# A change to a kernel

A Trainium2 kernel in raw Bass. Each change is traced through the code before it is run; then its result is given, and at the end why.

## The inputs

From the reference program:

~~~python
D_MODEL = 1024
BATCH = 1
SEQ = 1024
DEPTH = 1
ML_H = 4
ML_HD = D_MODEL // 8
ML_W = ML_H * ML_HD
ML_CONV = 4
ML_CHUNK = 64
ATT_H = 8
ATT_KV = 2
ATT_HD = 64
ATT_W = ATT_H * ATT_HD
WINDOW = 128
ATT_BLOCK = WINDOW
ROPE_THETA = 10000.0
MIX_W = ML_W + ATT_W
IN_COLS = 4 * ML_W + 2 * ML_H + ATT_W + 2 * ATT_KV * ATT_HD
D_FF = 2816
FFN_CONV = 3
N_MOD = 6
RMS_EPS = 1e-6
HEAD_DIM = 64
N_Q_HEADS = 8
N_KV_HEADS = 2
Q_PER_KV = N_Q_HEADS // N_KV_HEADS
ATTN_WIDTH = N_Q_HEADS * HEAD_DIM
KV_WIDTH = N_KV_HEADS * HEAD_DIM
ROPE_PAIRS = HEAD_DIM // 4
Q_BLOCK = 128
POOL_WINDOWS = (2, 4, 8, 16)
N_POOL_GROUPS = len(POOL_WINDOWS)
POOL_WIDTH = D_MODEL - ATTN_WIDTH
POOL_GROUP_DIM = POOL_WIDTH // N_POOL_GROUPS
MIX_WIDTH = ATTN_WIDTH + POOL_WIDTH
IN_WIDTH = ATTN_WIDTH + 2 * KV_WIDTH + POOL_WIDTH
D_FF_2 = ((8 * D_MODEL // 3 + 255) // 256) * 256
GRID_W = 64
EPS = 1e-6
_drawn_inputs = setup_inputs
def setup_inputs(seed=0):
    out = dict(first_inputs(seed))
    for name, value in second_inputs(seed + 1).items():
        if name != "x":
            out[name + "_2"] = value
    return out
def setup_inputs(seed=0):
    import zlib
    import numpy as np
    out = dict(_drawn_inputs(seed))
    spreads = {}
    factors = {'pre_mix_g': 3.751,
     'ml_conv_b': 8.0,
     'ml_i_b': 200.0,
     'ml_norm_g': 7.46,
     'attn_sinks': 8.0,
     'attn_norm_g': 4.042,
     'post_mix_g': 3.787,
     'pre_ffn_g': 2.773,
     'ffn_conv_b': 6.994,
     'post_ffn_g': 3.962,
     'norm1_g_2': 2.774,
     'q_norm_g_2': 8.0,
     'k_norm_g_2': 8.0,
     'pool_b_2': 6.442,
     'pool_scale_2': 3.127,
     'norm2_g_2': 7.709}
    for name, (base, spread) in spreads.items():
        noise = np.random.default_rng([zlib.crc32(name.encode()), seed]).standard_normal(out[name].shape)
        drawn = base * np.exp(spread * noise) if base else spread * noise
        out[name] = __import__('jax').numpy.asarray(drawn.astype(out[name].dtype))
    for name, factor in factors.items():
        out[name] = (out[name] * factor).astype(out[name].dtype)
    return out
~~~

## The kernel

This version passes the check below. Parts that the changes do not touch are left out, as marked.

~~~python
import math
from contextlib import ExitStack
import concourse.bass as bass
from concourse import mybir
F32 = mybir.dt.float32
F32R = mybir.dt.float32r
ALU = mybir.AluOpType
ACT = mybir.ActivationFunctionType
AX = mybir.AxisListType
P = 128
D = 1024
T = 1024
DK = D // P
NB = T // P
HALF = 512
FF = 2816
FT = FF // P
ML_H = 4
ML_W = ML_H * P
GATE_COL = 4 * ML_W
# ... lines 21 to 30 left out
N_FF = 3 * FT
# ... lines 32 to 69 left out
        self.eng, self.sem, self.n, self.box = eng, sem, start[0], start
# ... lines 71 to 80 left out
def block_kernel(nc, a, out):
    ctx = ExitStack()
    with ctx:
        def sb(name, shape, dt=F32):
            return ctx.enter_context(nc.sbuf_tensor(name, shape, dt))
        sems, cleared = {}, []
        def sem(name):
            if name not in sems:
                sems[name] = cleared.pop() if cleared else ctx.enter_context(nc.semaphore(name))
            return sems[name]
# ... lines 91 to 97 left out
        identF = sb("identF", [P, P])
# ... lines 99 to 102 left out
        causal = sb("causal", [P, P])
# ... lines 104 to 109 left out
        with nc.sbuf_tensor("row_hi", [P, RING * D], F32) as row_hi:
            pass
        whi = sb("whi", [P, RING, D], F32R)
        with nc.sbuf_tensor("row_lo", [P, RING * D], F32) as row_lo:
            pass
        wlo = sb("wlo", [P, RING, D], F32R)
        with nc.sbuf_tensor("chunk_work", [P, DK * T], F32) as chunk_work:
            pass
        hhi = sb("hhi", [P, DK, T], F32R)
        with nc.sbuf_tensor("lead_work", [P, DK * T], F32) as lead_work:
# ... lines 120 to 125 left out
        with nc.sbuf_tensor("arena_lead", [P, (FREE_KB - 32 - ATT_KB) * 256], F32), \
             nc.sbuf_tensor("query_operand", [P, ATT_KB * 256], F32R) as att_r, \
             nc.sbuf_tensor("hid_hi", [P, 4, T], F32R) as hidhi, \
             nc.sbuf_tensor("hid_lo", [P, 4, T], F32R) as hidlo:
            pass
        arena = sb("arena", [P, FREE_KB * 256])
        def ar(kb, *shape):
            n = 1
            for s in shape:
                n *= s
            v = arena[:, kb * 256:kb * 256 + n]
            if len(shape) == 2:
                return v.rearrange("p (a b) -> p a b", b=shape[1])
            return v
        ps = [ctx.enter_context(nc.psum_tensor(f"ps{i}", [P, T], F32)) for i in range(4)]
        up, down = ps[0:2], ps[2:4]
# ... lines 142 to 144 left out
        q_parts = nc.dram_tensor("query_parts", (P, NB, 4, 2, P), F32, kind="Internal").ap()
# ... lines 146 to 149 left out
        s_dve, s_pool = sem("dve_step"), sem("pool_step")
# ... lines 151 to 189 left out
        def ff_source(w, base, wg, wv, v0, wd):
            r = w.off - base
            if r < 4:
                kind, pair = r, 0
            elif r >= N_FF - 2:
                kind, pair = 4 + r - (N_FF - 2), FT - 2
            else:
                g, kind = (r - 4) // 6, (r - 4) % 6
# ... lines 198 to 302 left out
        par_turned, par_copied, c_done = sem("params_turned"), sem("params_copied"), sem("c_turned")
        x_turned, x_copied, x_squared, x_summed = sem("x_turned"), sem("x_copied"), sem("x_squared"), sem("x_summed")
        squares, x_sums = lead_work[:, :].rearrange("p (k t) -> p k t", t=T), up[0][:, :]
# ... lines 306 to 325 left out
        class Norm:
# ... lines 327 to 346 left out
            def act(self, act):
# ... lines 348 to 357 left out
                for k in range(DK):
                    act.wait_ge(self.scaled, last * DK + k + 1)
                    if self.shift is None:
                        ins = nc.scalar.activation(hhi[:, k, :], cbuf[:, k % 2, :], ACT.Copy)
                    else:
                        ins = nc.scalar.activation(hhi[:, k, :], cbuf[:, k % 2, :], ACT.Identity, bias=self.shift(k))
# ... lines 364 to 373 left out
            def dve(self, dve):
                src, y, last = self.src, self.y, self.rounds - 1
# ... lines 376 to 389 left out
                for k in range(DK + 1):
# ... lines 391 to 396 left out
                    if k >= 1:
                        j = k - 1
                        dve.wait_ge(self.op_hi, j + 1)
                        if self.shift is None:
                            ins = nc.vector.tensor_tensor(hlo[:, j, :], cbuf[:, j % 2, :],
                                                          hhi[:, j, :].bitcast(F32), ALU.subtract)
                        else:
                            ins = nc.vector.scalar_tensor_tensor(
# ... lines 405 to 410 left out
        with nc.Block("setup") as block:
            @block.gpsimd
            def _(pool):
# ... lines 414 to 436 left out
            def _(sp):
# ... lines 438 to 458 left out
                for g in range(2):
                    src = a["w_in"][0].rearrange("(k p) c -> p k c", p=P)[:, :, GATE_COL + 4 * g:GATE_COL + 4 * g + 4]
# ... lines 461 to 464 left out
            def _(pe):
# ... lines 466 to 502 left out
            def _(act):
# ... lines 504 to 509 left out
                for name, k in PAR_ROWS:
                    if not name.startswith("pad"):
                        src = srcs[name] if name in srcs else a[name].rearrange("a (j p) -> (a j) p", p=P)
# ... lines 513 to 533 left out
            def _(dve):
# ... lines 535 to 562 left out
        class HalfNorm:
# ... lines 564 to 596 left out
            def square(self, act, r, k, h, src):
# ... lines 598 to 602 left out
                nc.scalar.activation(cbuf[:, self.slot(r, k), tok], src[:, tok], ACT.Square).then_inc(self.squared[r], 1)
# ... lines 604 to 620 left out
            def rstd(self, r, h):
                return self.sums(0, h) if r < self.rounds - 1 else cbuf[:, 2, half(h)]
            def act_rstd(self, act, r, h):
# ... lines 624 to 627 left out
                act.wait_ge(self.log_done, self.logs)
# ... lines 629 to 646 left out
            def dve_operands(self, dve, h, ks):
                tok, n0 = half(h), h * DK
                for k in ks:
                    if k == 0:
                        dve.wait_ge(self.rstd_done[-1], h + 1)
                    if k < DK:
                        if k >= 2:
                            dve.wait_ge(self.op_lo, n0 + k - 1)
                        nc.vector.scalar_tensor_tensor(out=cbuf[:, k % 2, tok], in0=self.src[:, k, tok], scalar=self.gain(k),
                                                       in1=self.rstd(self.rounds - 1, h), op0=ALU.mult,
                                                       op1=ALU.mult).then_inc(self.scaled, 1)
                    if k >= 1:
                        j = k - 1
                        dve.wait_ge(self.op_hi, n0 + j + 1)
                        if self.shift is None:
                            ins = nc.vector.tensor_tensor(hlo[:, j, tok], cbuf[:, j % 2, tok],
                                                          hhi[:, j, tok].bitcast(F32), ALU.subtract)
                        else:
                            ins = nc.vector.scalar_tensor_tensor(
                                out=hlo[:, j, tok], in0=cbuf[:, j % 2, tok], scalar=self.shift(j),
                                in1=hhi[:, j, tok].bitcast(F32), op0=ALU.add, op1=ALU.subtract)
                        ins.then_inc(self.op_lo, 1)
            def act_operands(self, act, h, ks):
                tok = half(h)
                for k in ks:
                    act.wait_ge(self.scaled, h * DK + k + 1)
                    if self.shift is None:
                        ins = nc.scalar.activation(hhi[:, k, tok], cbuf[:, k % 2, tok], ACT.Copy)
                    else:
                        ins = nc.scalar.activation(hhi[:, k, tok], cbuf[:, k % 2, tok], ACT.Identity, bias=self.shift(k))
                    ins.then_inc(self.op_hi, 1)
            def park(self, sp):
                for h in range(2):
                    sp.wait_ge(self.x_sum, (h + 1) * DK)
                    sp.dma_start(x_park[:, :, half(h)], self.src[:, :, half(h)]).then_inc(self.parked, 16)
            def pe_quad(self, pe, w, early=None):
# ... lines 683 to 687 left out
                for h in range(2):
                    tok = half(h)
                    for k in range(DK):
# ... lines 691 to 695 left out
                        for t in range(2):
                            s, o = (w + t) % RING, quad[t][:, tok]
                            ws = slice(k * P, (k + 1) * P)
# ... lines 699 to 714 left out
        qk, vt = ar(0, DK, T), ar(32, ML_H, T)
        hml = qk[:, 0:ML_H, :]
        cos_1, sin_1, turned_sin = ar(48, T), ar(52, T), ar(56, T)
        late_row = [ar(48 + 4 * i, D) for i in range(3)]
        late_acc = [ar(60, D), ar(64, D)]
# ... lines 720 to 723 left out
        row_z, row_i, row_a, row_w, row_m, row_c = (
            arena[0:ML_H, kb * 256:kb * 256 + T] for kb in (32, 36, 40, 44, 60, 64))
        col_space = gateF[:, :, :].rearrange("p a b -> p (a b)")
        cols = col_space[:, 0:P].rearrange("p (a c h) -> p a c h", a=4, h=ML_H)
# ... lines 728 to 733 stand in the diff
        tables_in, raw_copied, rotated, rope_step = (sem("rope1_" + x) for x in ("tables", "copied", "rotated", "steps"))
        query_hi, query_lo = sem("query_hi"), sem("query_lo")
        hi_stored = [sem("query_hi_stored0"), sem("query_hi_stored1")]
        query_hi_of = [ar(16, T).bitcast(F32R), ar(20, T).bitcast(F32R)]
# ... lines 738 to 741 left out
        gate_sum, gate_row, rows_stored = sem("gate_sum"), sem("gate_rows"), sem("gate_rows_stored")
        g_dve, g_act, g_pe = sem("gates_vector"), sem("gates_scalar"), sem("gates_turned")
# ... lines 744 to 755 left out
        def in_sp(sp):
# ... lines 757 to 759 left out
            for t in range(4, N_IN + 4):
# ... lines 761 to 768 left out
                if t == N_IN + 2:
                    sp.wait_ge(rows_stored, 16)
                    sp.wait_ge(late_reduced, 6 - ADA_FIRST)
                    for c in range(0, NB, 2):
# ... lines 773 to 778 stand in the diff
            for hf in range(2):
                tok = slice(hf * HALF, (hf + 1) * HALF)
                for k in range(DK):
# ... lines 782 to 786 left out
            def rotate(n):
# ... lines 788 to 791 left out
                for hf in range(2):
                    tok = slice(hf * HALF, (hf + 1) * HALF)
                    mm = nc.tensor.matmul(down[0][:, tok], rotA[:, :], cbuf[:, t % 4, tok], start=True, stop=True)
                mm.then_inc(rotated, 1)
            for t in range(2, N_IN):
                pe.wait_ge(up_free, t + 1)
                product(pe, up[t % 2], At(t))
                if 2 <= t <= 6:
                    rotate(t - 2)
                if t == 6:
                    pe.wait_ge(g_act, 5)
                    for i, row in enumerate((row_i, row_z, row_w, row_m)):
                        for c in range(NB):
                            at = (i * NB + c) * ML_H
                            nc.tensor.transpose(gates_out[:, at:at + ML_H], row[:, c * P:(c + 1) * P],
                                                identF[0:ML_H, 0:ML_H])
                    for h in range(ML_H):
                        mm = nc.tensor.matmul(gates_out[:, P + h * NB:P + (h + 1) * NB], selF[:, h, :],
                                              chunks(row_w)[:, :, P - 1], start=True, stop=True)
# ... lines 811 to 816 left out
        def in_act(act):
            norm_mix.act(act)
            act.wait_ge(gate_loaded, 32)
            nc.scalar.activation(gateR[:, 0, :, :], gateF[:, :, :], ACT.Copy).then_inc(gate_hi, 1)
            for t in range(2):
                split_hi(act, At(t + AHEAD))
            for t in range(N_IN):
                if t >= 2:
                    split_hi(act, At(t + AHEAD))
                if 4 <= t < 8:
# ... lines 827 to 831 left out
                    nc.scalar.activation(query_hi_of[n % 2], cbuf[:, (t - 2) % 4, :], ACT.Copy).then_inc(query_hi, 1)
                multiplied(act, At(t))
                c, acc, kind = cbuf[:, t % 4, :], up[t % 2][:, :], kind_of(t)
                if kind == "qkv":
                    if t >= 4:
                        act.wait_ge(spilled[t % 4], 16)
                    nc.scalar.activation(c, acc, ACT.Copy).then_inc(up_free, 1)
                    act.wait_ge(up_free, t + 3)
                    act.sem_inc(raw_copied, 1)
                elif kind == "conv":
# ... lines 842 to 847 left out
                                         bias=par_col("ml_conv_b", t - 6)).then_inc(tap, 1)
                    act.wait_ge(up_free, t + 3)
                    nc.scalar.activation(qk[:, t - 6, :], c, ACT.Silu).then_inc(conv, 1)
# ... lines 851 to 856 stand in the diff
                    act.wait_ge(conv, 8)
                    nc.scalar.activation(c, acc, ACT.Sigmoid).then_inc(up_free, 1)
# ... lines 859 to 864 left out
                if t == 2:
                    act.wait_ge(g_dve, 4)
                    nc.scalar.activation(row_a, row_a, ACT.Exp, scale=-1.0).then_inc(g_act, 1)
                    act.wait_ge(g_act, 1)
                    nc.scalar.activation(row_a, row_a, ACT.Ln, bias=onesF[0:ML_H, 0:1]).then_inc(g_act, 1)
                if t == 5:
                    act.wait_ge(g_dve, 12)
                    nc.scalar.activation(row_w, row_w, ACT.Exp).then_inc(g_act, 1)
                    nc.scalar.activation(row_z, row_z, ACT.Exp).then_inc(g_act, 1)
                    nc.scalar.activation(row_m, row_m, ACT.Exp, scale=-1.0).then_inc(g_act, 1)
        def in_dve(dve):
            n = [0]
            def link(ins):
                ins.then_inc(g_dve, 1)
# ... lines 879 to 901 left out
            def gates_scans():
                dve.wait_ge(g_act, 2)
# ... lines 904 to 922 left out
            for t in range(N_IN):
# ... lines 924 to 942 left out
                if t == 7:
                    dve.wait_ge(g_pe, 1)
                    nc.vector.tensor_copy(cols[:, :, :, :].rearrange("p a c h -> p (a c h)"),
                                          gates_out[:, 0:P])
                    nc.vector.tensor_copy(decay[:, :, :].rearrange("p h c -> p (h c)"),
                                          gates_out[:, P:P + ML_H * NB]).then_inc(g_dve, 1)
# ... lines 949 to 963 left out
        def in_pool(pool):
# ... lines 965 to 970 left out
            def query(n):
                t = n + 2
                c, hi = cbuf[:, t % 4, :], query_hi_of[n % 2]
                pool.wait_ge(query_hi, n + 1)
                nc.gpsimd.tensor_tensor(c.bitcast(F32R), c, hi.bitcast(F32), ALU.subtract).then_inc(query_lo, 1)
                store_query(pool, n, 0, hi.bitcast(F32), hi_stored[n % 2])
                pool.wait_ge(query_lo, n + 1)
                store_query(pool, n, 1, c, spilled[t % 4])
# ... lines 979 to 986 stand in the diff
        n_up[0] += N_IN
        def heads(v, width=P):
            return v.rearrange("p (h t) -> p h t", t=width)
        VA = P + 1
        work_at = [0]
        def work(*shape):
            n, at = math.prod(shape), work_at[0]
# ... lines 994 to 1008 stand in the diff
        rows_in = [sem(f"chunk_rows{i}") for i in range(NB // 2)]
        c_scaled_by = sem("chunk_scale")
        gate_in, kv_in = [sem("chunk_gates0"), sem("chunk_gates1")], [sem("chunk_key_in"), sem("chunk_value_in")]
# ... lines 1012 to 1020 stand in the diff
            for i in (2, 3):
                sp.wait_ge(spilled[i], 48)
                sp.dma_start(cbuf[:, i, :], spill[:, i + 2, :]).then_inc(kv_in[i - 2], 16)
            for i in range(2):
                sp.wait_ge(spilled[i], 64)
            sp.wait_ge(used, N_IN)
# ... lines 1027 to 1037 stand in the diff
                    pool.wait_ge(c_update, c - 1)
                nc.gpsimd.tensor_tensor(value_w[c % 2], value_tok[c % 2],
                                        cols[:, 1, c, :].unsqueeze(2).to_broadcast([P, ML_H, VA]),
                                        ALU.mult).then_inc(c_values, 1)
            def gains_of(c):
                pool.wait_ge(gate_in[c % 2], 16 * (c // 2 + 1))
                nc.gpsimd.tensor_tensor(gate_tok[c % 2], gate_tok[c % 2],
                                        par_col("ml_norm_g", 0, 4).unsqueeze(2).to_broadcast([P, ML_H, P]),
                                        ALU.mult).then_inc(c_gain, 1)
            pool.wait_ge(g_dve, 13)
# ... lines 1048 to 1073 stand in the diff
                w = weights_[c % 2]
                for h in range(ML_H):
# ... lines 1076 to 1085 stand in the diff
                act.wait_ge(c_var, 2 * c + 2)
                nc.scalar.activation(v, v, ACT.Ln, bias=eps, scale=1.0 / P).then_inc(c_log, 1)
                act.wait_ge(c_log, c + 1)
                nc.scalar.activation(v, v, ACT.Exp, scale=-0.5).then_inc(c_rstd, 1)
# ... lines 1090 to 1095 left out
            for c in range(NB):
                if c + 1 < NB:
                    exponentials(c + 1)
                if 2 <= c < 6:
                    keys.act_key(act, (c - 2) // 2, c % 2)
# ... lines 1101 to 1103 left out
                rstd(c)
        def chunk_pe(pe, keys):
            def turn(c):
# ... lines 1107 to 1109 left out
                for h in range(ML_H):
                    nc.tensor.transpose(ps_k[:, h, :], qk[:, 4 + h, tok(c)], identF[:, :])
                    nc.tensor.transpose(ps_v[:, h, :], vt[:, h, tok(c)], identF[:, :])
                    mm = nc.tensor.matmul(ps_s[:, h, :], qk[:, 4 + h, tok(c)], qk[:, h, tok(c)], start=True, stop=True)
                mm.then_inc(c_turned, 1)
            def update(c):
# ... lines 1116 to 1146 stand in the diff
            pe.wait_ge(g_dve, 13)
            pe.wait_ge(up_free, N_IN)
            turn(0)
            turn(1)
            pe.wait_ge(up_free, N_IN + 2)
            update(0)
            for c in range(NB):
# ... lines 1154 to 1160 stand in the diff
            pe.wait_ge(kv_in[1], 16)
# ... lines 1162 to 1245 stand in the diff
            scale(NB - 1)
            gated(NB - 1)
        cos_t, sin_t = ar(40, T), ar(44, T)
        gflat = gateR[:, :, :, :].rearrange("p i a b -> p (i a b)")
        hflat, lflat = hhi[:, :, :].rearrange("p k t -> p (k t)"), hlo[:, :, :].rearrange("p k t -> p (k t)")
        def attention(name, full, stage, ka, va):
# ... lines 1252 to 1254 left out
            ptile = ML_H * P
# ... lines 1256 to 1277 left out
            names = ["keys", "klo", "zeros", "vturned", "vhi", "vlo", "scores", "stat", "neg_max", "exp", "recip", "scaled",
                     "turned", "p_hi", "p_lo", "pv", "out"]
            names += ["out_copy"] if full else ["sum", "band", "sinks", "sink_arg"]
            S = {x: sem(f"{name}_{x}") for x in names}
            sink_neg, sink_pos = down[1][:, HALF:HALF + 8], down[1][:, HALF + 8:HALF + 16]
            class Keys:
                def act_key(self, act, g, r):
                    nc.scalar.activation(khh[64 * r:64 * r + 64, g, pad:kn], ka[64 * g:64 * g + 64, :],
                                         ACT.Copy).then_inc(S["keys"], 1)
# ... lines 1287 to 1291 left out
                def act_values(self, act):
                    act.wait_ge(S["vturned"], 1)
                    nc.scalar.activation(vall[:, pad // P:, :, 64:128], self.turned(), ACT.Copy).then_inc(S["vhi"], 1)
# ... lines 1295 to 1297 left out
                def pool_key(self, pool, g):
                    pool.wait_ge(S["keys"], 2 * g + 2)
                    nc.gpsimd.tensor_tensor(klo[0:64, g, pad:kn], ka[64 * g:64 * g + 64, :],
                                            khh[64 * g:64 * g + 64, g, pad:kn].bitcast(F32), ALU.subtract).then_inc(S["klo"], 1)
                    pool.wait_ge(S["klo"], g + 1)
# ... lines 1303 to 1306 left out
                def dve_keys(self, dve, g):
                    dve.wait_ge(S["keys"], 2 * g + 2)
# ... lines 1309 to 1319 left out
            ps_t = down[0]
# ... lines 1321 to 1364 left out
            parts = 4 if full else 1
            q_in = [[sem(f"{name}_queries{j}_{b}") for b in range(2)] for j in range(parts)]
            first_block = At(0)
            with nc.Block(name) as block:
                @block.sync
                def _(sp):
                    def fetch(n):
                        q = qsts[n.off % 2].rearrange("p j s t -> p (j s t)").bitcast(F32)
                        w = 1024 // parts
                        src = q_parts[:, bass.ds(n.val(), 1), :, :, :].rearrange("p n j s t -> p (n j s t)")
# ... lines 1375 to 1377 left out
                        for j in range(parts):
                            if full and n.off == 0 and n.i is None:
                                lead.sp_query(sp, j)
                            sp.dma_start(q[:, j * w:(j + 1) * w], src[:, j * w:(j + 1) * w]).then_inc(q_in[j][n.off % 2], 16)
# ... lines 1382 to 1387 left out
                def _(act):
                    def exponentials(n, e):
# ... lines 1390 to 1393 left out
                        if full:
                            nc.scalar.activation(prob[sl], up[sl][:, :], ACT.Exp, scale=SC, bias=st[:, sl, 4:5],
                                                 accum_out=st[:, sl, 8:9]).then_inc(S["exp"], 1)
                        else:
                            for r in range(4):
                                nc.scalar.activation(prob[sl][:, r * wk:(r + 1) * wk], up[sl][:, r * wk:(r + 1) * wk],
                                                     ACT.Exp, scale=SC, bias=st[:, sl, 4 + r:5 + r],
                                                     accum_out=st[:, sl, 8 + r:9 + r])
# ... lines 1402 to 1428 left out
                    def take_out(n, gr, g):
                        act.wait_ge(S["pv"], gr.val(add=1))
                        for half in range(2):
                            o_ = ps_o[side(gr)][0:64, :].rearrange("p (j s t) -> p j s t", s=2, t=P)[:, :, half, :]
                            ins = nc.scalar.activation(qa[64 * half:64 * half + 64, 2 * g:2 * g + 2, tokens(n)], o_,
# ... lines 1434 to 1441 left out
                def _(pool):
# ... lines 1443 to 1467 left out
                def _(pe):
                    def scores(n, e, first=False):
# ... lines 1470 to 1482 left out
                        else:
                            mask = 0 if n.off == 0 and n.i is None else 1
                            keys = bass.ds(n.val(P), 2 * P)
# ... lines 1486 to 1497 left out
                    def turn(n, e):
                        u, sl = unit(n, e), e % 2
                        pe.wait_ge(S["scaled"], u.val(add=1))
                        for h in range(2):
                            ge(pe, S["p_lo"], At(2 * u.off + h, u.i, 2 * u.per), -1)
                            for k in range(4):
                                src = prob[sl][:, (4 * h + k) * P:(4 * h + k + 1) * P] if full else \
# ... lines 1505 to 1508 left out
                    def values(gr, g, last, keys=range(nkc)):
                        if keys[0] == 0:
                            pe.wait_ge(S["p_lo"], last.val(2, 2))
                            ge(pe, S["out"], gr, -1 if full else 0)
                        if not full:
                            pe.wait_ge(S["band"], gr.half(1, 1))
                        o_ = ps_o[side(gr)]
                        for k in keys:
                            if full:
                                v = vall[:, k, g, :]
                                nc.tensor.matmul(o_, v, pths[g][:, k, :], start=(k == 0), stop=False,
                                                 skip_group_check=True)
                                mm = nc.tensor.matmul(o_[0:64, :], v[:, 64:128], ptls[g][:, k, :], start=False,
                                                      stop=(k == nkc - 1), skip_group_check=True)
                            else:
                                v = vband[(gr.off // 2) % 2][:, (2 * k + g) * P:(2 * k + g + 1) * P]
                                v_lo, v_hi = v[:, 0:64], v[:, 64:128]
                                nc.tensor.matmul(o_[0:64, :], v_hi, pths[g][:, k, :], start=(k == 0), stop=False)
                                nc.tensor.matmul(o_[0:64, :], v_lo, pths[g][:, k, :], start=False, stop=False)
                                mm = nc.tensor.matmul(o_[0:64, :], v_hi, ptls[g][:, k, :], start=False,
                                                      stop=(k == nkc - 1))
                        if keys[-1] == nkc - 1:
                            mm.then_inc(S["pv"], 1)
# ... lines 1532 to 1561 left out
                def _(dve):
# ... lines 1563 to 1596 left out
                    def outputs(n, gr, g):
                        dve.wait_ge(S["out_copy"], gr.val(add=1))
                        for half in range(2):
                            o_ = ps_o[side(gr)][0:64, :].rearrange("p (j s t) -> p j s t", s=2, t=P)[:, :, half, :]
                            t_ = otmp[0:64, :].rearrange("p (j s t) -> p j s t", s=2, t=P)[:, :, half, :]
                            ins = nc.vector.tensor_tensor(qa[64 * half:64 * half + 64, 2 * g:2 * g + 2, tokens(n)],
                                                          o_, t_, ALU.add)
                        ins.then_inc(S["out"], 1)
# ... lines 1605 to 1614 left out
                    def body(n, more):
# ... lines 1616 to 1624 left out
                            if gr is not None and full:
                                outputs(n if e >= units else n + (-1), gr, 1 - e // units)
                        if not more and full:
                            outputs(n, group(n, per_n - 1), 1)
                    query_blocks(dve, ahead, body)
        lasting = ("weights_loaded0", "weights_loaded1", "weights_hi", "weights_lo", "tiles_multiplied", "up_free",
                   "dve_step", "spilled0", "spilled1", "spilled2", "spilled3", "gate_rows_stored",
                   "query_hi_stored0", "query_hi_stored1")
        used_up = [n for n in sems if n not in lasting]
        class FirstLead:
            def __init__(self, keys):
                self.keys = keys
            def sp(self, sp):
                in_sp(sp)
                chunk_sp(sp)
            def act(self, act):
                in_act(act)
                chunk_act(act, self.keys)
                self.keys.act_values(act)
                act.wait_ge(c_done, NB)
                for i in range(2):
                    act.wait_ge(spilled[i], 64)
            def pool(self, pool):
                in_pool(pool)
                chunk_pool(pool, self.keys)
                pool.wait_ge(c_done, NB)
# ... lines 1651 to 1657 stand in the diff
                in_dve(dve)
                chunk_dve(dve, self.keys)
                dve.wait_ge(c_done, NB)
            def dve_second(self, dve):
                self.keys.dve_values(dve)
        attention("attn", False, FirstLead, cbuf[:, 2, :], cbuf[:, 3, :])
        class Mix:
            def __init__(self):
                self.squared, self.summed, self.log_done, self.rstd_done = (
                    sem("mix_" + x) for x in ("squares", "sums", "logs", "rstd"))
# ... lines 1668 to 1671 left out
            def act(self, act):
                def hi(j):
                    nc.scalar.activation(hhi[:, j, :], self.tile(j), ACT.Copy).then_inc(self.op_hi, 1)
# ... lines 1675 to 1677 left out
                for j in range(4):
                    nc.scalar.activation(cbuf[:, j, :], self.tile(4 + j), ACT.Square).then_inc(self.squared, 1)
# ... lines 1680 to 1746 left out
        class OutFirst(OutProjection):
# ... lines 1748 to 1751 left out
            def act(self, act):
                norm, base = self.norm, self.base
                self.lead.act(act)
                for t in range(4):
# ... lines 1756 to 1758 left out
                    self.take(act, t, 0, up[t % 2]).then_inc(up_free, 1)
# ... lines 1760 to 1823 left out
        def feed_forward(name, base, y, conv_gelu, lead, norm, tail=None, next_w=None, finish=None):
# ... lines 1825 to 2006 left out
            def act_program(act):
# ... lines 2008 to 2051 left out
                def tail_operands():
                    nc.scalar.preload_act_table_set(LN_EXP)
                    act.wait_ge(F["plo"], FT)
                    def squares(h, k):
# ... lines 2056 to 2315 left out
        tables, squared, summed, logs, roots, normed, turned, stepped, q_hi, q_lo, passed = (
            sem("rope2_" + x) for x in ("tables", "squares", "sums", "logs", "rstd", "normed", "rotated", "steps",
                                        "hi", "lo", "passed"))
# ... lines 2319 to 2695 left out
~~~

## The check

Each version is built for the chip and then run in the instruction-level simulator with its race detector on. The run must end, and the outputs must be finite and agree with the reference within bounds. A version can fail by a data race, a semaphore race, a deadlock, NaN or inf, wrong values, a read of memory that it has not written, or a refusal by the build. The simulator fills memory that was never written with NaN and refuses most reads of bytes that still belong to an earlier tile.

## Change 1, to the kernel above

~~~diff
--- before.py
+++ after.py
@@ -728,6 +728,8 @@
         decay = col_space[:, P:P + ML_H * NB].rearrange("p (h c) -> p h c", c=NB)
         m0 = small[0:ML_H, 44:52]
         rows_dram = nc.dram_tensor("gate_rows", (ML_H, T), F32, kind="Internal").ap()
+        gains_dram = nc.dram_tensor("gain_rows", (ML_H, T), F32, kind="Internal").ap()
+        gains_stored = sem("gain_rows_stored")
         KEY_SCALE = math.log(float(P) ** -0.5)
         tap, conv, conv_step = sem("ml_tap"), sem("ml_conv"), sem("ml_conv_step")
         spilled = [sem(f"spilled{i}") for i in range(4)]
@@ -773,6 +775,9 @@
                         two = slice(c * P, (c + 2) * P)
                         sp.dma_start(row_bc[:, :, two], rows_dram[:, two].partition_broadcast(P))\
                           .then_inc(rows_in[c // 2], 16)
+                    sp.wait_ge(gains_stored, 16)
+                    for c in range(3):
+                        gain_load(sp, c)
         def in_pe(pe):
             norm_mix.pe_pair(pe, 0, 0)
             pe.wait_ge(gate_hi, 2)
@@ -851,6 +856,7 @@
                 elif kind == "v":
                     if t == 14:
                         act.wait_ge(rows_stored, 16)
+                        act.wait_ge(gains_stored, 16)
                         act.wait_ge(g_pe, 1)
                     nc.scalar.activation(vt[:, t - 14, :], acc, ACT.Copy).then_inc(up_free, 1)
                 else:
@@ -979,8 +985,11 @@
             query(0)
             pool.wait_ge(g_dve, 8)
             pool.dma_start(rows_dram, row_a).then_inc(rows_stored, 16)
-            for n in range(1, 4):
-                query(n)
+            query(1)
+            query(2)
+            pool.wait_ge(g_act, 4)
+            pool.dma_start(gains_dram, row_w).then_inc(gains_stored, 16)
+            query(3)
             for t in range(18, N_IN):
                 pool.wait_ge(up_free, t + 3)
                 pool.dma_start(spill[:, t - 18, :], cbuf[:, t % 4, :]).then_inc(spilled[t % 4], 16)
@@ -994,15 +1003,27 @@
             work_at[0] += n
             v = chunk_work[:, at:at + n]
             return v.rearrange("p (a b) -> p a b", b=shape[1]) if len(shape) == 2 else v
-        weights_, key_tok, gate_tok = ([work(ML_H, P) for _ in range(2)] for _ in range(3))
-        value_tok, value_w, numer = ([work(ML_H, VA) for _ in range(2)] for _ in range(3))
-        state, squares_c = work(ML_H, VA), work(ML_H, P)
-        stats = [[work(ML_H) for _ in range(6)] for _ in range(2)]
+        weights_, key_tok, gate_tok, scaled = ([work(ML_H, P) for _ in range(2)] for _ in range(4))
+        value_tok, value_w, state = ([work(ML_H, VA) for _ in range(2)] for _ in range(3))
+        last_head = [work(VA) for _ in range(2)]
+        squares_c = work(ML_H, P)
+        stats = [[work(ML_H) for _ in range(3)] for _ in range(2)]
+        gained = [lead_work[:, 6912 + 512 * i:7424 + 512 * i].rearrange("p (h t) -> p h t", t=P) for i in range(2)]
+        gain_rows = [ar(64 + 2 * i, ML_H, P) for i in range(3)]
         row_bc = ar(48, ML_H, T)
-        ps_heads = [up[h // 2][:, (h % 2) * HALF:(h % 2) * HALF + 3 * VA].rearrange("p (a b) -> p a b", b=VA)
-                    for h in range(ML_H)]
+        THREE = 3 * VA
+        ps_main = [up[0][:, i * HALF:i * HALF + THREE].rearrange("p (h b) -> p h b", b=VA) for i in range(2)]
+        ps_update = up[1][:, 0:THREE].rearrange("p (h b) -> p h b", b=VA)
+        ps_last, ps_last_update = up[1][:, HALF:HALF + VA], up[1][:, HALF + VA:HALF + 2 * VA]
         ps_k, ps_v = heads(down[0][:, 0:512]), heads(down[0][:, 512:1024])
         ps_s, ps_t = heads(down[1][:, 0:512]), heads(down[1][:, 512:1024])
+        def main_of(c, h):
+            return ps_main[c % 2][:, h, :] if h < 3 else ps_last
+        def update_of(h):
+            return ps_update[:, h, :] if h < 3 else ps_last_update
+        gains_in = [sem(f"chunk_gain_rows{i}") for i in range(3)]
+        def gain_load(sp, c):
+            sp.dma_start(gain_rows[c % 3], gains_dram[:, c * P:(c + 1) * P].partition_broadcast(P)).then_inc(gains_in[c % 3], 16)
         qa = ar(16, 4, T)
         ka, va = ar(32, T), ar(36, T)
         kvq = ar(16, 6, T)
@@ -1012,9 +1033,9 @@
         c_turned, c_tokens, c_arg, c_exp, c_weights, c_values, c_gain = (
             sem("chunk_" + x) for x in ("turned", "tokens", "exponents", "exps", "weights", "values", "gains"))
         c_main, c_update, c_out = (sem("chunk_" + x) for x in ("outputs", "update", "out_turned"))
-        c_state, c_zero, c_num, c_den, c_sq, c_var, c_log, c_rstd, c_scaled, c_done = (
-            sem("chunk_" + x) for x in ("state", "zero", "numerators", "den", "squares", "var", "logs", "rstd", "scaled",
-                                        "done"))
+        c_state, c_zero, c_last, c_den, c_sq, c_var, c_log, c_rstd, c_scaled, c_done, c_gained = (
+            sem("chunk_" + x) for x in ("state", "ones", "last_head", "den", "squares", "var", "logs", "rstd", "scaled",
+                                        "done", "gained"))
         def tok(c):
             return slice(c * P, (c + 1) * P)
         def chunk_sp(sp):
@@ -1027,11 +1048,23 @@
             for b in range(2):
                 sp.dma_start(gate_tok[b], spill[:, 0:4, tok(b)]).then_inc(gate_in[b], 16)
             for c in range(2, NB):
+                if c + 1 < NB:
+                    sp.wait_ge(c_gained, c - 1)
+                    gain_load(sp, c + 1)
                 sp.wait_ge(c_done, c - 1)
                 sp.dma_start(gate_tok[c % 2], spill[:, 0:4, tok(c)]).then_inc(gate_in[c % 2], 16)
             for i in range(2):
                 sp.wait_ge(hi_stored[i], 64)
         def chunk_pool(pool, keys):
+            def exponents(c):
+                pool.wait_ge(rows_in[c // 2], 16)
+                if c >= 2:
+                    pool.wait_ge(c_main, c - 1)
+                nc.gpsimd.tensor_tensor(weights_[c % 2], row_bc[:, :, tok(c)],
+                                        causal[:, :].unsqueeze(1).to_broadcast([P, ML_H, P]), ALU.add).then_inc(c_arg, 1)
+            def gained_queries(c):
+                pool.wait_ge(gains_in[c % 3], 16 * (c // 3 + 1))
+                nc.gpsimd.tensor_tensor(gained[c % 2], qk[:, 0:ML_H, tok(c)], gain_rows[c % 3], ALU.mult).then_inc(c_gained, 1)
             def values(c):
                 pool.wait_ge(c_tokens, c + 1)
                 if c >= 2:
@@ -1048,26 +1081,34 @@
             multiplied(pool, At(N_IN - 1))
             nc.gpsimd.memset(value_tok[0][:, :, P:VA], 1.0)
             nc.gpsimd.memset(value_tok[1][:, :, P:VA], 1.0).then_inc(c_zero, 1)
-            pool.wait_ge(c_zero, 2)
+            exponents(0)
+            exponents(1)
+            pool.wait_ge(c_zero, 1)
             values(0)
+            gained_queries(0)
+            gained_queries(1)
             gains_of(0)
             values(1)
             gains_of(1)
             pool.wait_ge(c_gain, 2)
             keys.pool_zeros(pool)
             for c in range(2, NB):
-                values(c)
-                if c >= NB - 2:
-                    pool.wait_ge(c_values, c + 1)
-                    keys.pool_key(pool, c - NB + 2)
+                exponents(c)
+                gained_queries(c)
+                if c < NB - 1:
+                    values(c)
                 gains_of(c)
+            pool.wait_ge(c_gain, NB)
+            for g in range(2):
+                keys.pool_key(pool, g)
         def chunk_act(act, keys):
             def tokens(c):
                 act.wait_ge(c_turned, c + 1)
                 if c >= 2:
                     act.wait_ge(c_update, c - 1)
                     act.wait_ge(c_main, c - 1)
-                nc.scalar.activation(key_tok[c % 2], ps_k, ACT.Copy)
+                if c < NB - 1:
+                    nc.scalar.activation(key_tok[c % 2], ps_k, ACT.Copy)
                 nc.scalar.activation(value_tok[c % 2][:, :, 0:P], ps_v, ACT.Copy).then_inc(c_tokens, 1)
             def exponentials(c):
                 act.wait_ge(c_arg, c + 1)
@@ -1076,10 +1117,10 @@
                     ins = nc.scalar.activation(w[:, h, :], w[:, h, :], ACT.Exp, bias=cols[:, 0, c, h:h + 1])
                 ins.then_inc(c_exp, 1)
             def squares_of(c):
-                act.wait_ge(c_num, c + 1)
+                act.wait_ge(c_den, 5 * c + 4)
                 for h in range(ML_H):
-                    ins = nc.scalar.activation(squares_c[:, h, :], numer[c % 2][:, h, 0:P], ACT.Square,
-                                               accum_out=stats[c % 2][1][:, h:h + 1])
+                    src = main_of(c, h)[:, 0:P] if h < 3 else last_head[c % 2][:, 0:P]
+                    ins = nc.scalar.activation(squares_c[:, h, :], src, ACT.Square, accum_out=stats[c % 2][1][:, h:h + 1])
                 ins.then_inc(c_sq, 1)
             def rstd(c):
                 v = stats[c % 2][2]
@@ -1116,31 +1157,35 @@
                 pe.wait_ge(c_tokens, c + 1)
                 pe.wait_ge(c_values, c + 1)
                 if c:
-                    pe.wait_ge(c_num, c)
+                    pe.wait_ge(c_state, c)
+                    pe.wait_ge(c_last, c)
                 for h in range(ML_H):
-                    mm = nc.tensor.matmul(ps_heads[h][:, 2, :], key_tok[c % 2][:, h, :], value_w[c % 2][:, h, :],
+                    mm = nc.tensor.matmul(update_of(h), key_tok[c % 2][:, h, :], value_w[c % 2][:, h, :],
                                           start=True, stop=True)
                 mm.then_inc(c_update, 1)
             def outputs(c):
-                if c:
-                    pe.wait_ge(c_state, c)
-                    pe.wait_ge(c_num, c)
-                else:
-                    pe.wait_ge(c_zero, 2)
-                for h in range(ML_H):
-                    nc.tensor.matmul(ps_heads[h][:, 1, :], qk[:, h, tok(c)], state[:, h, :], start=True, stop=True)
                 pe.wait_ge(c_weights, c + 1)
                 pe.wait_ge(c_tokens, c + 1)
+                pe.wait_ge(c_zero, 1)
+                if c:
+                    pe.wait_ge(c_gained, c + 1)
+                    pe.wait_ge(c_state, c)
+                    pe.wait_ge(c_last, c)
+                if c >= 2:
+                    pe.wait_ge(c_scaled, c - 1)
                 for h in range(ML_H):
-                    mm = nc.tensor.matmul(ps_heads[h][:, 0, :], weights_[c % 2][:, h, :], value_tok[c % 2][:, h, :],
-                                          start=True, stop=True)
+                    mm = nc.tensor.matmul(main_of(c, h), weights_[c % 2][:, h, :], value_tok[c % 2][:, h, :],
+                                          start=True, stop=(c == 0))
+                    if c:
+                        mm = nc.tensor.matmul(main_of(c, h), gained[c % 2][:, h, :], state[c % 2][:, h, :],
+                                              start=False, stop=True)
                 mm.then_inc(c_main, 1)
             def turn_back(c):
                 pe.wait_ge(c_scaled, c + 1)
                 if c:
                     pe.wait_ge(c_done, c)
                 for h in range(ML_H):
-                    mm = nc.tensor.transpose(ps_t[:, h, :], numer[c % 2][:, h, 0:P], identF[:, :])
+                    mm = nc.tensor.transpose(ps_t[:, h, :], scaled[c % 2][:, h, :], identF[:, :])
                 mm.then_inc(c_out, 1)
             pe.wait_ge(conv, 8)
             pe.wait_ge(late_done, 6 - ADA_FIRST)
@@ -1154,7 +1199,7 @@
                 outputs(c)
                 if c + 2 < NB:
                     turn(c + 2)
-                if c + 1 < NB:
+                if c + 1 < NB - 1:
                     update(c + 1)
                 if c:
                     turn_back(c - 1)
@@ -1162,84 +1207,72 @@
             keys.pe(pe)
             return lambda: turn_back(NB - 1)
         def chunk_dve(dve, keys):
-            def exponents(c):
-                dve.wait_ge(rows_in[c // 2], 16)
-                if c >= 2:
-                    dve.wait_ge(c_main, c - 1)
-                nc.vector.tensor_tensor(weights_[c % 2], row_bc[:, :, tok(c)],
-                                        causal[:, :].unsqueeze(1).to_broadcast([P, ML_H, P]), ALU.add).then_inc(c_arg, 1)
             def weigh(c):
                 dve.wait_ge(c_exp, c + 1)
                 dve.wait_ge(c_turned, c + 1)
                 nc.vector.tensor_tensor(weights_[c % 2], weights_[c % 2], ps_s, ALU.mult).then_inc(c_weights, 1)
+            def last_of(c):
+                dve.wait_ge(c_main, c + 1)
+                nc.vector.tensor_copy(last_head[c % 2], ps_last).then_inc(c_last, 1)
             def new_state(c):
+                old, new = state[c % 2], state[(c + 1) % 2]
                 dve.wait_ge(c_update, c + 1)
-                dve.wait_ge(c_main, c + 1)
-                if c:
+                if c == 0:
+                    nc.vector.tensor_copy(new[:, 0:3, :], ps_update)
+                    ins = nc.vector.tensor_copy(new[:, 3, :], ps_last_update)
+                else:
                     dve.wait_ge(c_state, c)
-                for h in range(ML_H):
-                    ins = nc.vector.scalar_tensor_tensor(out=state[:, h, :], in0=state[:, h, :],
-                                                         scalar=decay[:, h, c:c + 1], in1=ps_heads[h][:, 2, :],
-                                                         op0=ALU.mult, op1=ALU.add)
+                    for h in range(ML_H):
+                        ins = nc.vector.scalar_tensor_tensor(out=new[:, h, :], in0=old[:, h, :],
+                                                             scalar=decay[:, h, c:c + 1], in1=update_of(h),
+                                                             op0=ALU.mult, op1=ALU.add)
                 ins.then_inc(c_state, 1)
-            def numerators(c):
-                n = numer[c % 2]
-                dve.wait_ge(c_main, c + 1)
-                if c >= 2:
-                    dve.wait_ge(c_out, c - 1)
-                for i in range(2):
-                    nc.vector.tensor_copy(n[:, 2 * i:2 * i + 2, :],
-                                          up[i].rearrange("p (a b) -> p a b", b=HALF)[:, :, 0:VA]).then_inc(c_den, 1)
-                for h in range(ML_H):
-                    dve.wait_ge(c_den, 5 * c + h // 2 + 1)
-                    ins = nc.vector.scalar_tensor_tensor(out=n[:, h, :], in0=ps_heads[h][:, 1, :],
-                                                         scalar=cols[:, 2, c, h:h + 1], in1=n[:, h, :],
-                                                         op0=ALU.mult, op1=ALU.add)
-                ins.then_inc(c_num, 1)
             def denominators(c):
-                n, r = numer[c % 2], stats[c % 2][0]
-                d = n[:, :, P]
-                dve.wait_ge(c_num, c + 1)
-                nc.vector.scalar_tensor_tensor(out=r, in0=d, scalar=-1.0, in1=d, op0=ALU.mult,
-                                               op1=ALU.max).then_inc(c_den, 1)
-                dve.wait_ge(c_den, 5 * c + 3)
-                nc.vector.tensor_tensor(r, r, cols[:, 3, c, :], ALU.max).then_inc(c_den, 1)
+                r, low = stats[c % 2][0], cols[:, 3, c, :]
+                parts = ((slice(0, 3), ps_main[c % 2][:, :, P]), (slice(3, 4), last_head[c % 2][:, P:VA]))
+                dve.wait_ge(c_last, c + 1)
+                for hs, d in parts:
+                    nc.vector.tensor_tensor(r[:, hs], d, low[:, hs], ALU.max).then_inc(c_den, 1)
+                for i, (hs, d) in enumerate(parts):
+                    dve.wait_ge(c_den, 5 * c + i + 1)
+                    nc.vector.scalar_tensor_tensor(out=r[:, hs], in0=d, scalar=-1.0, in1=r[:, hs], op0=ALU.mult,
+                                                   op1=ALU.max).then_inc(c_den, 1)
                 dve.wait_ge(c_den, 5 * c + 4)
                 nc.vector.reciprocal(r, r).then_inc(c_den, 1)
             def variance(c):
-                r, q, v = stats[c % 2][0:3]
+                r, q, v = stats[c % 2]
                 dve.wait_ge(c_den, 5 * c + 5)
                 dve.wait_ge(c_sq, c + 1)
                 nc.vector.tensor_tensor(v, q, r, ALU.mult).then_inc(c_var, 1)
                 dve.wait_ge(c_var, 2 * c + 1)
                 nc.vector.tensor_tensor(v, v, r, ALU.mult).then_inc(c_var, 1)
             def scale(c):
-                n, r, v = numer[c % 2][:, :, 0:P], stats[c % 2][0], stats[c % 2][2]
+                r, v = stats[c % 2][0], stats[c % 2][2]
                 dve.wait_ge(c_rstd, c + 1)
+                if c >= 2:
+                    dve.wait_ge(c_out, c - 1)
                 nc.vector.tensor_tensor(v, v, r, ALU.mult).then_inc(c_scaled_by, 1)
                 dve.wait_ge(c_scaled_by, c + 1)
-                nc.vector.tensor_tensor(n, n, v.unsqueeze(2).to_broadcast([P, ML_H, P]), ALU.mult)\
+                nc.vector.tensor_tensor(scaled[c % 2][:, 0:3, :], ps_main[c % 2][:, :, 0:P],
+                                        v[:, 0:3].unsqueeze(2).to_broadcast([P, 3, P]), ALU.mult)
+                nc.vector.tensor_scalar(scaled[c % 2][:, 3, :], last_head[c % 2][:, 0:P], v[:, 3:4], None, ALU.mult)\
                   .then_inc(c_scaled, 1)
             def gated(c):
                 dve.wait_ge(c_out, c + 1)
                 dve.wait_ge(c_gain, c + 1)
                 nc.vector.tensor_tensor(hml[:, :, tok(c)], ps_t, gate_tok[c % 2], ALU.mult).then_inc(c_done, 1)
             multiplied(dve, At(N_IN - 1))
-            nc.vector.memset(state, 0.0).then_inc(c_zero, 1)
             keys.dve_pads(dve)
-            exponents(0)
-            exponents(1)
             weigh(0)
             for c in range(NB):
                 if c + 1 < NB:
                     weigh(c + 1)
-                new_state(c)
-                numerators(c)
+                last_of(c)
                 denominators(c)
+                if c + 1 < NB:
+                    new_state(c)
                 if c:
                     scale(c - 1)
-                if c + 2 < NB:
-                    exponents(c + 2)
                 variance(c)
                 if c:
                     gated(c - 1)
@@ -1651,7 +1684,7 @@
             def pe(self, pe):
                 in_pe(pe)
                 self.last_turn = chunk_pe(pe, self.keys)
-                pe.wait_ge(c_num, NB)
+                pe.wait_ge(c_scaled, NB)
             def pe_second(self, pe):
                 self.last_turn()
             def dve(self, dve):
~~~

### Trace

1. The diff, in order.
 - Adds `gains_dram` and `gains_stored`.
 - `in_sp` waits for `gains_stored` and loads gain rows 0..2.
 - ACT at `t == 14` also waits for `gains_stored`.
 - Pool stores `row_w` between `query(2)` and `query(3)`.
 - `chunk_work` is repacked; `gained` is added in `lead_work`, `gain_rows` at arena 64, and `up` gets new PSUM views.
 - `c_num` becomes `c_last`; `c_gained` is added.
 - `chunk_sp` refills the gain rows.
 - Pool takes over `exponents` and `gained_queries`, and skips `values(7)`; both `pool_key` calls move to the end.
 - ACT skips `key_tok` for c=7 and squares from PSUM.
 - PE accumulates the weighted values and state term in one group.
 - DVE gets `last_of`, a ping-pong state, new denominators and a new scale.
 - The final PE wait becomes `c_scaled`.

2. Is `row_w` stored at the right stage? `g_act` gets 2 increments at t=2, then 3 (`row_w` Exp), 4 (`row_z`), 5 (`row_m`) at t=5. ScalarE is strict FIFO, so `g_act` 4 covers the Exp of `row_w`. The store reads 44..48 KB on 4 partitions. The next printed writer is `vt[:, 3, :]` at t=17; ACT already stopped at t=14 on `act.wait_ge(gains_stored, 16)`. Does it deadlock? `query(1)` and `query(2)` need ACT work at t=5 and 6 if the partly omitted loop issues one per t from 4; the store needs t=5. Neither needs t=14.

3. Gain rows. Each is 4*128*4 = 2 KiB, so three occupy 64..70 KB. `row_c` and `late_acc[1]` also live at 64..68. The loads follow `late_reduced` and `gains_stored`, which implies `g_act` 4 and so `g_dve` 12. The lines reading `row_c`, the value of FREE_KB and any other tenant of 68..70 are left out.
 Refill: at c=2, load(3) overwrites slot 0 after `c_gained` 1, hence after query 0. At c=6, load(7) waits for 5, so `gained_queries(4)` has read slot 1. `gained_queries(7)` waits for 48 on slot 1: loads 1, 4, 7 give 48. The DRAM view broadcasts to [128, 4, 128], matching the tile.

4. Space. Eight [4,128] tiles take 4096 floats; six [4,129] tiles 3096; `last_head` 258; `squares_c` 512; stats 24. Sum 7986 of 8192. `gained` ends at 6912+1024 = 7936 of 8192. The attention operands' placement in `lead_work` is left out.

5. PSUM, bank by bank. `ps_main[0]` and `[1]` are the two banks of `up[0]`; `ps_update` is bank 0 of `up[1]`; `ps_last` and `ps_last_update` share bank 1. 3*129 = 387 floats fit within 512. Can a `start=True` clear an unfinished sum? Each head's second matmul directly follows its first, before the next head starts, so no open group loses its bits. At c=0 the sole matmul has `stop=True`.

6. Does PE write a bank being read? `outputs(c)` waits for `c_state` c, `c_last` c and, from c=2, `c_scaled` c-1. For c=2, that means state 1, last head 1 and scale 0 are done; scale 0 follows ACT's squares through `c_rstd`. `update(c+1)` waits for `c_last` c+1 and `c_state` c+1, protecting the shared bank.
 Could `new_state(1)` read `ps_last_update` while `outputs(1)` writes `ps_last`? DVE first runs `last_of(1)`, which waits for `c_main` 2.
 ACT against DVE: squares wait for `c_den` 5c+4. The four max operations supply that count; reciprocal, the fifth, uses only SBUF. DVE rereads that bank only in `scale(c)`, after `c_rstd`.

7. State. `new_state(0)` copies the update into `state[1]`, equal to decay times zero plus update; `outputs(1)` reads `state[1]`. `new_state(1)` reads `[1]` and writes `[0]`, with `c_state` 1 waited. `new_state(2)` overwrites `[1]` after `c_main` 3, so `outputs(1)` is finished. Updates 0..6 and states 0..6 match; `outputs(7)` asks for `c_state` 7, and `tokens(7)` asks for `c_update` 6. The removed state memset has no reader left, and `c_zero` now counts just the Pool memset, so its waits of 1 are reachable.

8. Arithmetic. Old: weights product plus `cols[:, 2]` (from `row_w`) times query·state. New: the query is multiplied by `row_w` per token before the same contraction, which is equal. The denominator is max(-d, max(d, low)), again the same. Column P receives both terms.

9. Pool buffers. `exponents(c)` waits for `c_main` c-1, freeing both `weights_[c % 2]` and `gained[c % 2]`. All its new operands are SBUF. Are queries ready for `gained_queries(0)`? `values(0)` before it waits for `c_tokens` 1, through `c_turned`, after PE waits for `conv` 8. Can `gated(0)` overwrite `hml` under that read? DVE reaches it after `c_main` 2, and `outputs(1)` waited for `c_gained` 2.

10. DVE reuse. `last_of(c)` overwrites `last_head` after `c_main` c+1, which includes `c_scaled` c-1. `scaled` is guarded by `c_out` c-1. `v` is read after `c_scaled_by`.

11. Is there a cycle through Pool's new order? Middle trip: `exponents(5)` follows `gains_of(4)`, whose load needs `c_done` 3, hence `gated(2)` in DVE trip 3 and `turn_back(2)` in PE trip 3. PE trip 3 needs `update(4)`, so `values(4)`, which precedes `gains_of(4)`. DVE needs `exponents(5)` only in trip 4. At the end, `gains_of(7)` needs `c_done` 6 and `pool_key` follows; `gated(5)` comes before the deferred last transpose. The PE wait `c_scaled` 8 needs `c_out` only up to 7. No cycle appears in printed lines; ACT lines 1101 to 1103 and the waits of `turn` are omitted.

12. Semaphore reuse. `lasting` holds `gate_rows_stored`, the `spilled` and the `query_hi_stored` names, all raised by Pool DMAs, but not `gain_rows_stored`, which therefore joins `used_up`. Is its clear unordered? Both SP and ACT waited for its full 16 in the attention block, and nothing raises it later. The clearing code is left out. The Trainium skill's DMA page says in "Rules for kernel authors" that a DMA semaphore must be dedicated and zero at first DMA use; whether reuse of a Pool-raised one is refused cannot be read here. This stays a risk.

13. Weighing: no printed line yields a certain fault. The riskiest new accesses are PE writes into banks still serving as numerators, closed by `pe.wait_ge(c_scaled, c - 1)`, and the shared bank, closed by `dve.wait_ge(c_main, c + 1)` in `last_of`. What remains is the reuse of `gain_rows_stored` and unseen tenants of 68..70 KB. The forecast is a pass.

Verdict before the run: it passes the check (chance of passing: 68 in 100).

### Result

The version failed with a semaphore race.

~~~text
SemaphoreRace: Pool (I-4183) drains, which waits for semaphore $156  to reach 16, the software DGE's count for the DMAs it queued on it, but the semaphore is at 0 after being decremented or cleared by Pool (I-1466) without a dma_reset: on hardware Pool is still waiting (dma_reset the semaphore before clearing it).
~~~

## Trying a fix

Step 12 of the trace already found this fault: `gain_rows_stored`, raised by the Pool DMA of `row_w` and absent from `lasting`, joins `used_up`. Semaphore $156 is likely that one: cleared at I-1466 without a dma_reset, it reads 0 where Pool's drain expects 16. Listing it in `lasting` keeps the count.

~~~diff
--- before.py
+++ after.py
@@ -1663,5 +1663,5 @@
         lasting = ("weights_loaded0", "weights_loaded1", "weights_hi", "weights_lo", "tiles_multiplied", "up_free",
                    "dve_step", "spilled0", "spilled1", "spilled2", "spilled3", "gate_rows_stored",
-                   "query_hi_stored0", "query_hi_stored1")
+                   "query_hi_stored0", "query_hi_stored1", "gain_rows_stored")
         used_up = [n for n in sems if n not in lasting]
         class FirstLead:
~~~

With the name in `lasting` the semaphore is neither cleared nor handed out again, so Pool's drain finds the 16 that its one DMA gave. The risk is the semaphore total: one fewer returns to `cleared`, so a later `sem` call may allocate a fresh one, and the number at 156 suggests room below 256. Unseen tenants of the arena at 68 to 70 KB may still hide a second fault. A pass is likely. Chance of passing: 85 in 100.

The patched version passed the check.

The run confirms that exempting `gain_rows_stored` removes the reported race, and that no second fault lay behind it in the simulator; the patched version was not run on a chip. The patch is a cure: nothing clears the counted semaphore and no wait is added. It gives up one semaphore for reuse. The try's "neither cleared nor handed out again" rests on clearing code that is left out.

## Why change 1 failed

The deciding rule, that a semaphore must not be cleared without a dma_reset while a later Pool drain still waits for the software DGE's count on it, comes from the message, which says that hardware would still be waiting; no chip run shows it. In the passing kernel the sibling `gate_rows_stored`, raised by a Pool DMA in the same way, was protected by its entry in `lasting`.

The trace in hindsight. Step 12 found the place but kept it only as a risk. It tested whether SP and ACT had already waited for the full 16. That bears on the order between increment, waits and clear, but not on the count that Pool's drain still expects. It then moved the question to reuse, citing the rule that a DMA semaphore must be zero at first use; the reported fault needs no reuse, since the clear is enough. "Nothing raises it later" is true only of the name: `cleared.pop()` can hand the same semaphore to a new name.

The printed tuple gave the clue. It keeps `gate_rows_stored`, `spilled0` to `spilled3` and both `query_hi_stored` names, which step 12 itself grouped together as raised by Pool DMAs. The new store was the exception. Step 13 called the PSUM bank writes the riskiest accesses, listed this beside the unseen tenants of 68 to 70 KB as a mere remainder and forecast a pass; it should have ranked this first. The space sum of 7986 floats and the counts of `c_den`, `c_gained` and `c_zero` stand on a recount.

To carry over. When a change adds a semaphore raised by a Pool DMA, check whether any later code clears or recycles it without a dma_reset. Compare it with how the existing Pool-raised semaphores are exempted, even if every waiter has already seen the full count.
